# A change to a kernel

A Trainium2 kernel in raw Bass for eight cores. Each change is traced through the code before it is run; then its result is given, and at the end why.

## The inputs

From the reference program:

~~~python
D_MODEL = 1024
BATCH = 8
SEQ = 4096
DEPTH = 1
HEAD_DIM = 64
DIL_GROUPS = ((128, 1), (512, 4), (2048, 16))
DIL_HEADS = 4
DIL_WIDTH = len(DIL_GROUPS) * DIL_HEADS * HEAD_DIM
DIL_OUT = DIL_HEADS * HEAD_DIM
SWA_Q_HEADS = 16
SWA_KV_HEADS = 2
SWA_REP = SWA_Q_HEADS // SWA_KV_HEADS
SWA_WINDOW = 128
SWA_Q_WIDTH = SWA_Q_HEADS * HEAD_DIM
SWA_KV_WIDTH = SWA_KV_HEADS * HEAD_DIM
N_ALIBI_HEADS = SWA_Q_HEADS + len(DIL_GROUPS) * DIL_HEADS
ATTN_BLOCK = 128
SPLIT_SIZES = (DIL_WIDTH, DIL_WIDTH, DIL_WIDTH, SWA_Q_WIDTH, SWA_KV_WIDTH, SWA_KV_WIDTH, D_MODEL, D_MODEL)
SPLIT_POINTS = tuple(sum(SPLIT_SIZES[:i + 1]) for i in range(len(SPLIT_SIZES) - 1))
IN_COLS = sum(SPLIT_SIZES)
N_EXPERTS = 32
TOP_K = 4
D_FF = 1024
SWIGLU_LIMIT = 7.0
SWIGLU_ALPHA = 1.702
MOE_BLOCK = 128
LN_EPS = 1e-5
DEEPNORM_ALPHA = (2 * DEPTH) ** 0.25
DEEPNORM_BETA = (8 * DEPTH) ** -0.25
NEG_INF = -1e30
def setup_inputs(seed: int = 0) -> dict:
    key = jax.random.key(seed)
    ks = jax.random.split(key, 20)
    f32 = jnp.float32
    beta = DEEPNORM_BETA
    col_scale = jnp.concatenate([
        jnp.ones((2 * DIL_WIDTH,), f32), jnp.full((DIL_WIDTH,), beta, f32),
        jnp.ones((SWA_Q_WIDTH + SWA_KV_WIDTH,), f32), jnp.full((SWA_KV_WIDTH,), beta, f32),
        jnp.ones((2 * D_MODEL,), f32)])
    nrm = lambda k, shape: jax.random.normal(k, shape, f32)
    return {
        "x": nrm(ks[0], (BATCH, SEQ, D_MODEL)),
        "w_in": nrm(ks[1], (DEPTH, D_MODEL, IN_COLS)) * (D_MODEL ** -0.5) * col_scale,
        "sinks": 0.5 * nrm(ks[2], (DEPTH, SWA_Q_HEADS)),
        "w_proj_a": nrm(ks[3], (DEPTH, DIL_OUT, D_MODEL)) * (DIL_OUT ** -0.5),
        "w_proj_b": nrm(ks[4], (DEPTH, SWA_Q_WIDTH, D_MODEL)) * (SWA_Q_WIDTH ** -0.5),
        "w_out": nrm(ks[5], (DEPTH, D_MODEL, D_MODEL)) * (D_MODEL ** -0.5) * beta,
        "ln1_g": 1.0 + 0.05 * nrm(ks[6], (DEPTH, D_MODEL)),
        "ln1_b": 0.02 * nrm(ks[7], (DEPTH, D_MODEL)),
        "router_w": nrm(ks[8], (DEPTH, D_MODEL, N_EXPERTS)) * (D_MODEL ** -0.5),
        "router_b": 0.01 * nrm(ks[9], (DEPTH, N_EXPERTS)),
        "w_gate": nrm(ks[10], (DEPTH, N_EXPERTS, D_MODEL, D_FF)) * (D_MODEL ** -0.5),
        "b_gate": 0.02 * nrm(ks[11], (DEPTH, N_EXPERTS, D_FF)),
        "w_up": nrm(ks[12], (DEPTH, N_EXPERTS, D_MODEL, D_FF)) * (D_MODEL ** -0.5),
        "b_up": 0.02 * nrm(ks[13], (DEPTH, N_EXPERTS, D_FF)),
        "w_down": nrm(ks[14], (DEPTH, N_EXPERTS, D_FF, D_MODEL)) * (D_FF ** -0.5) * beta,
        "b_down": 0.02 * nrm(ks[15], (DEPTH, N_EXPERTS, D_MODEL)),
        "ln2_g": 1.0 + 0.05 * nrm(ks[16], (DEPTH, D_MODEL)),
        "ln2_b": 0.02 * nrm(ks[17], (DEPTH, D_MODEL)),
    }
~~~

## The kernel

This version passes the check below. Parts that the changes do not touch are left out, as marked.

~~~python
import numpy as np
from contextlib import ExitStack
import concourse.bass as bass
import concourse.mybir as mybir
from concourse.bass_utils import run_bass_kernel_spmd
F32 = mybir.dt.float32
BF16 = mybir.dt.bfloat16
I32 = mybir.dt.int32
U32 = mybir.dt.uint32
AF = mybir.ActivationFunctionType
ALU = mybir.AluOpType
AX = mybir.AxisListType
S = 4096
D = 1024
NT = S // 128
NCORES = 8
ALPHA = 2.0 ** 0.25
LN_EPS = 1e-5
NEG = -1.0e30
NE = 32
CAP = 640
NB = CAP // 128
SG = CAP // 2
NSLOT = NE * CAP
# ... lines 25 to 29 left out
def host_consts():
# ... lines 31 to 34 left out
    for m, (maxd, scale) in enumerate(MASKS):
# ... lines 36 to 70 left out
class Own:
    def __init__(self, sem):
        self.sem, self.n = sem, 0
    def mark(self, inst):
        inst.then_inc(self.sem, 1)
        self.n += 1
def build():
    nc = bass.Bass("TRN2", target_bir_lowering=False)
    x = nc.dram_tensor("x", [S, D], F32, kind="ExternalInput").ap()
    w_in = nc.dram_tensor("w_in", [D, IN_COLS], F32, kind="ExternalInput").ap()
# ... lines 81 to 83 left out
    out = nc.dram_tensor("out", [S, D], F32, kind="ExternalOutput").ap()
# ... lines 85 to 87 left out
    wpa_d = nc.dram_tensor("w_proj_a", [256, D], F32, kind="ExternalInput").ap()
    wpb_d = nc.dram_tensor("w_proj_b", [D, D], F32, kind="ExternalInput").ap()
    wo_d = nc.dram_tensor("w_out", [D, D], F32, kind="ExternalInput").ap()
    lnp_d = nc.dram_tensor("lnp", [128, 4 * D], F32, kind="ExternalInput").ap()
    rw_d = nc.dram_tensor("router_w", [D, 32], F32, kind="ExternalInput").ap()
    rb_d = nc.dram_tensor("rb", [128, 32], F32, kind="ExternalInput").ap()
    cst_d = nc.dram_tensor("cst", [128, 320], F32, kind="ExternalInput").ap()
    wgate_d = nc.dram_tensor("w_gate", [32, D, D], F32, kind="ExternalInput").ap()
    wup_d = nc.dram_tensor("w_up", [32, D, D], F32, kind="ExternalInput").ap()
    wdown_d = nc.dram_tensor("w_down", [32, D, D], F32, kind="ExternalInput").ap()
    bgu_d = nc.dram_tensor("bgu", [128, 512], F32, kind="ExternalInput").ap()
    bdn_d = nc.dram_tensor("b_down", [32, D], F32, kind="ExternalInput").ap()
    y32_d = nc.dram_tensor("y32_scratch", [S, D], F32, kind="ExternalOutput").ap()
    xs_d = nc.dram_tensor("xs_scratch", [NSLOT, D], BF16, kind="ExternalOutput").ap()
    ys_d = nc.dram_tensor("ys_scratch", [NSLOT + 128, D], BF16, kind="ExternalOutput").ap()
    gs_d = nc.dram_tensor("gs_scratch", [NSLOT, 1], F32, kind="ExternalOutput").ap()
    gT_d = nc.dram_tensor("gT_scratch", [32, S], F32, kind="ExternalOutput").ap()
    es = ExitStack()
    with es:
        def sb(name, shape, dt, st=es):
            return st.enter_context(nc.sbuf_tensor("sb_" + name, shape, dt))
        def ps(name, shape, dt, st=es):
            return st.enter_context(nc.psum_tensor("ps_" + name, shape, dt))
        def sem(name):
            return es.enter_context(nc.semaphore(name))
# ... lines 113 to 119 left out
        idx_all = sb("idx_all", [128, NT * 4], I32)
        gate_all = sb("gate_all", [128, NT * 4], F32)
        cst = sb("cst", [128, 320], F32)
        utri, ones_f, iota_e, ebase = cst[:, 0:128], cst[:, 128:256], cst[:, 256:288], cst[:, 288:320]
        W0 = sb("W0", [128, 8192], BF16)
        OT0 = sb("OT0", [128, 5120], BF16)
        XM = sb("XM", [128, 36864], BF16)
        xm = XM[:].rearrange("p (c t) -> p c t", c=8)
        xT, mT = xm[:, :, 512:S + 512], xm[:, :, 0:S]
        v_own = Own(sem("v_own"))
# ... lines 130 to 132 left out
        with ExitStack() as p1:
            negd = sb("negd", [128, 4, 256], F32, p1)
            QT = [sb("QT%d" % i, [128, S + 128], BF16, p1) for i in range(2)]
            KT = [sb("KT0", [128, S], BF16, p1), OT0]
            V = [sb("V%d" % i, [128, NT, 2, 65], BF16, p1) for i in range(2)]
            wq = [sb("wq%d" % i, [128, 8, 128], BF16, p1) for i in range(2)]
            wk = [sb("wk%d" % i, [128, 8, 128], BF16, p1) for i in range(2)]
            wv = [sb("wv%d" % i, [128, 8, 128], BF16, p1) for i in range(2)]
            bias = [sb("bias%d" % i, [128, 2, 512], F32, p1) for i in range(2)]
            tmp = [sb("tmp%d" % i, [128, 2, 512], F32, p1) for i in range(2)]
            PT = [sb("PT%d" % i, [128, 2, 512], BF16, p1) for i in range(4)]
            ob = [sb("ob%d" % i, [128, 4, 2, 64], BF16, p1) for i in range(2)]
            raw = [sb("raw%d" % i, [128, 2, 2, 65], F32, p1) for i in range(3)]
            den = [sb("den%d" % i, [128, 2, 2], F32, p1) for i in range(2)]
            minus = sb("minus", [128, 4, 2], F32, p1)
            with ExitStack() as p0:
                xb = [sb("xb%d" % i, [128, 4, D], BF16, p0) for i in range(2)]
                pst = [ps("pst%d" % i, [128, 1024], BF16, p0) for i in range(4)]
            nd = [sb("nd%d" % i, [128, 4, 3, 2, 65], F32, p1) for i in range(2)]
            oc = [sb("oc%d" % i, [128, 4, 2, 64], BF16, p1) for i in range(2)]
            pS = [ps("pS%d" % i, [128, 2, 512], F32, p1) for i in range(2)]
            pj = [ps("pj%d" % i, [128, 512], F32, p1) for i in range(2)]
            pO = [ps("pO%d" % i, [128, 2, 2, 65], F32, p1) for i in range(2)]
# ... lines 156 to 171 left out
        def sp_1(e):
# ... lines 173 to 175 left out
            for u in range(NU):
# ... lines 177 to 189 left out
                elif g > 0:
                    i = nd - 1
                    r = DIL[g]
                    nbs = NT // r
# ... lines 194 to 202 left out
        def pool_1(e):
# ... lines 204 to 224 left out
            def bias_of(j):
# ... lines 226 to 228 left out
                for h in range(2):
                    for kb in range(2):
                        m = e.tensor_scalar(out=bias[j % 2][:, h, kb * 256:(kb + 1) * 256], in0=negd[:, g, :],
                                            scalar1=float(slopes_of(g, p)[h]), scalar2=None, op0=ALU.mult)
                m.then_inc(s1_bias, 1)
            def sums_in(i):
                pp, t = i // 8, i % 8
                if i == 0:
                    e.wait_ge(s0_tr, NT)
# ... lines 238 to 244 left out
            def combine(i):
# ... lines 246 to 248 left out
                p_own.mark(e.tensor_tensor(out=b[:, :, 0, :, :], in0=b[:, :, 0, :, :], in1=b[:, :, 1, :, :], op=ALU.add))
                e.wait_ge(p_own.sem, p_own.n)
                p_own.mark(e.tensor_tensor(out=b[:, :, 0, :, :], in0=b[:, :, 0, :, :], in1=b[:, :, 2, :, :], op=ALU.add))
# ... lines 252 to 254 left out
                p_own.mark(e.tensor_tensor(out=b[:, :, 0, :, 64], in0=b[:, :, 0, :, 64], in1=minus[:], op=ALU.pow))
                e.wait_ge(p_own.sem, p_own.n)
                p_own.mark(e.tensor_tensor(out=oc[i % 2][:], in0=b[:, :, 0, :, 0:64],
# ... lines 258 to 263 left out
            p_own.mark(e.memset(minus[:], -1.0))
# ... lines 265 to 297 left out
        def pe_1(e):
# ... lines 299 to 308 left out
            def group(n):
# ... lines 310 to 329 left out
                else:
                    r = 1 if j < 0 else DIL[JOBS[j][0]]
                    nbs = NT // r
# ... lines 333 to 352 left out
            def values(u):
                j, t = u // 16, u % 16
                g = JOBS[j][0]
                nbs = NT // DIL[g]
# ... lines 357 to 399 left out
        def place_of(n):
# ... lines 401 to 406 left out
            dst = QT[j % 2] if kind == "Q" else KT[d]
            if r == 1:
                return dst[:, tg * 512:(tg + 1) * 512], pj[n % 2][:]
            w = 512 // r
            return (dst[:, 0:S].rearrange("p (r m) -> p r m", r=r)[:, :, tg * w:(tg + 1) * w],
                    pj[n % 2][:].rearrange("p (m r) -> p r m", r=r))
        def act_1(e):
            def take(n):
                e.wait_ge(s1_pj, n + 1)
                dst, src = place_of(n)
                e.copy(out=dst, in_=src).then_inc(s1_pja, 1)
# ... lines 418 to 449 left out
        def dve_1(e):
            def take(n):
                e.wait_ge(s1_pj, n + 1)
                dst, src = place_of(n)
                e.tensor_copy(out=dst, in_=src).then_inc(s1_pjv, 1)
            def turned(tg):
                for k in (1, 3):
                    i = tg * 4 + k
                    e.wait_ge(s0_tr, i + 1)
                    e.tensor_copy(out=xT[:, :, i * 128:(i + 1) * 128], in_=pst[k][:].rearrange("p (c t) -> p c t", c=8)).then_inc(s0_ev, 1)
            def result(u):
                p, t = JOBS[u // 16][1], u % 16
                ns = outs(u)[1]
                i = (ns - 1) // 2
                b = u % 2
                e.wait_ge(s1_pv, u + 1)
                v_own.mark(e.tensor_tensor(out=den[b][:], in0=pO[b][:, :, :, 64],
                                           in1=esink[:, p, :].unsqueeze(1).to_broadcast([128, 2, 2]), op=ALU.add))
                e.wait_ge(v_own.sem, v_own.n)
                v_own.mark(e.reciprocal(out=den[b][:], in_=den[b][:]))
                e.wait_ge(v_own.sem, v_own.n)
                if i >= 2 and t % 2 == 0:
                    e.wait_ge(d_ob[i % 2], 16 * (i // 2))
                e.tensor_tensor(out=ob[i % 2][:, t % 2 * 2:t % 2 * 2 + 2, :, :], in0=pO[b][:, :, :, 0:64],
                                in1=den[b][:].unsqueeze(3).to_broadcast([128, 2, 2, 64]), op=ALU.mult).then_inc(s1_ov, 1)
            e.wait_ge(d_ident, 16)
            e.tensor_copy(out=identb[:], in_=ident[:]).then_inc(s1_set, 1)
            turned(0)
            for tg in range(8):
                if tg + 1 < 8:
                    turned(tg + 1)
                for n in range(3 * tg, 3 * tg + 3):
                    if not by_act(n):
                        take(n)
            e.wait_ge(s1_esink, 1)
            for u in range(NU + 2):
                if u < NU:
                    j = u // 16
                    w = width(JOBS[j][0])
                    if u % 16 == 0:
                        e.wait_ge(s1_bias, j + 1)
                    e.wait_ge(s1_sc, u + 1)
                    if u >= 2:
                        e.wait_ge(s1_exp, u - 1)
                    e.tensor_tensor(out=tmp[u % 2][:, :, 0:w], in0=pS[u % 2][:, :, 0:w], in1=bias[j % 2][:, :, 0:w],
                                    op=ALU.add).then_inc(s1_add, 1)
                    for n in groups_at(u):
                        if not by_act(n):
                            take(n)
                if u >= 2 and JOBS[(u - 2) // 16][0] == 0:
                    result(u - 2)
        NSL = 8 * NT // 4
        pW = ExitStack()
        W = [W0] + [sb("W%d" % i, [128, 8192], BF16, pW) for i in range(1, 5)]
        def quarter(q, kind):
            n = 3 * q + kind
            w, m = (0, n) if n < 3 else (1 + (n - 3) // 4, (n - 3) % 4)
            return W[w][:, m * 2048:(m + 1) * 2048].rearrange("p (c f) -> p c f", c=8)
        wga, wgb, wpb = [[quarter(q, kind) for q in range(4)] for kind in range(3)]
        wpa = W0[:, 6144:8192].rearrange("p (c f) -> p c f", c=2)
        wo = W[4][:].rearrange("p (c f) -> p c f", c=8)
        oT = [OT0[:].rearrange("p (c t) -> p c t", c=10), W[3][:, 2048:7168].rearrange("p (c t) -> p c t", c=10)]
        NYB = 3
        with ExitStack() as p2:
            rw = sb("rw", [128, 8, 32], F32, p2)
            rb = sb("rb", [128, 32], F32, p2)
            ln1 = sb("ln1", [128, 2, 1024], F32, p2)
            sa = sb("sa", [128, 512], F32, p2)
            sb_ = sb("sb", [128, 512], F32, p2)
            xz = [sb("xz%d" % i, [128, D], F32, p2) for i in range(4)]
            ybf = [W[3][:, 7168:8192]] + [sb("ybf%d" % i, [128, D], BF16, p2)[:] for i in range(1, NYB)]
            yT = sb("yT", [128, 8, 128], F32, p2)
            stats = sb("stats", [128, 12], F32, p2)
            mv = [sb("mv%d" % i, [128, 4], F32, p2) for i in range(2)]
            nhalf = sb("nhalf", [128, 1], F32, p2)
            lg = sb("lg", [128, 32], F32, p2)
            top8 = sb("top8", [128, 8], F32, p2)
            idx8 = sb("idx8", [128, 8], U32, p2)
            idxf = [sb("idxf%d" % i, [128, 4], F32, p2) for i in range(2)]
            mask = sb("mask", [128, 32], F32, p2)
            slotf = sb("slotf", [128, 32], F32, p2)
            ovf = sb("ovf", [128, 32], F32, p2)
            lim = sb("lim", [128, 32], F32, p2)
            CNT = sb("CNT", [128, 32], F32, p2)
            oh = sb("oh", [128, 4, 4, 32], F32, p2)
            j4 = sb("j4", [128, 4, 32], F32, p2)
            gd = sb("gd", [128, 4, 32], F32, p2)
            gts = oh[0:32, :, :, :].rearrange("p t k x -> p (t k x)")
            slotk = sb("slotk", [128, 4, 4], F32, p2)
            okk = sb("okk", [128, 4, 4], F32, p2)
            e16 = sb("e16", [128, 4, 4], F32, p2)
            s4 = sb("s4", [128, 4], F32, p2)
            GA, GB, PA, PB, Z0, Z1, TB, CL = [ps("B%d" % i, [128, 512], F32, p2) for i in range(8)]
        d_c2, d_wpa, d_wo2 = sem("d_c2"), sem("d_wpa"), sem("d_wo2")
        d_w2 = [sem("d_w2_%d" % i) for i in range(4)]
        d_oT = [sem("d_oT%d" % i) for i in range(2)]
        d_x2 = [sem("d_x2_%d" % i) for i in range(4)]
        d_y32 = [sem("d_y32_%d" % i) for i in range(4)]
        d_xs2 = [sem("d_xs2_%d" % i) for i in range(NYB)]
        d_gs2, d_gts = sem("d_gs2"), sem("d_gts")
        s2_ga, s2_gb, s2_pa, s2_pb, s2_o, s2_rt, s2_lg, s2_ps, s2_gt = (sem("s2_" + n) for n in (
            "ga", "gb", "pa", "pb", "o", "rt", "lg", "ps", "gt"))
        s2_sa, s2_sb, s2_yTe, s2_yb, s2_e, s2_gts = (sem("s2_" + n) for n in ("sa", "sb", "yTe", "yb", "e", "gts"))
        s2_ma, s2_mb, s2_z, s2_var, s2_y, s2_mask, s2_dif, s2_clr, s2_idx, s2_gate, s2_gd = (sem("s2_" + n) for n in (
# ... lines 554 to 559 left out
        def tile_at(s, first):
            t = s - first
            return t // 2 if t >= 0 and t % 2 == 0 and t // 2 < NT else None
# ... lines 563 to 574 left out
        def pool_2w(e):
            for q in range(1, 4):
                quarter_in(e, q)
            for hf in range(2):
                hs = slice(hf * 512, (hf + 1) * 512)
# ... lines 580 to 589 left out
        def sp_2(e):
# ... lines 591 to 597 left out
            for s in range(NSLOTS):
# ... lines 599 to 602 left out
                if T is not None:
                    e.wait_ge(s2_y, T + 1)
                    e.dma_start(out=y32_d[T * 128:(T + 1) * 128, :], in_=xz[T % 4][:]).then_inc(d_y32[T % 4], 16)
                T = tile_at(s, 5)
                if T is not None:
                    x_in2(T)
                k = group_at(s, GT_AT)
                if k is not None:
                    e.wait_ge(s2_gts, k + 1)
                    e.dma_start(out=gT_d[:, k * 512:(k + 1) * 512], in_=gts).then_inc(d_gts, 16)
# ... lines 613 to 615 left out
        def pe_2(e):
# ... lines 617 to 640 left out
            def output(t):
                T, hf = t // 2, t % 2
# ... lines 643 to 648 left out
                for dc in range(8):
                    m = e.matmul(out=(Z0, Z1)[hf][:], lhsT=mT[:, dc, T * 128:(T + 1) * 128], rhs=wo[:, dc, hf * 512:(hf + 1) * 512],
                                 start=(dc == 0), stop=(dc == 7))
                m.then_inc(s2_o, 1)
            def router_tr(t):
                T, hf = t // 2, t % 2
                if hf == 0:
# ... lines 656 to 659 left out
                if k is not None:
                    e.wait_ge(s2_gts, k + 1)
                for c4 in range(4):
                    c = hf * 4 + c4
# ... lines 664 to 676 left out
            def gates_tr(k):
                e.wait_ge(s2_gd, k + 1)
                e.wait_ge(s2_yTe, min(8 * k + GT_AT - Y_AT, 2 * NT))
# ... lines 680 to 682 left out
            for s in range(NSLOTS):
# ... lines 684 to 686 left out
                if k is not None:
# ... lines 688 to 690 left out
                if 0 <= s - 8 < 2 * NT:
                    output(s - 8)
                T = tile_at(s, LOGITS_AT)
                if T is not None:
                    logits(T)
                if 0 <= s - Y_AT < 2 * NT:
                    router_tr(s - Y_AT)
                T = tile_at(s, POS_AT)
                if T is not None:
                    pos(T)
        def act_2(e):
            for s in range(NSLOTS):
                k = group_at(s, GT_AT)
                if k is not None:
# ... lines 705 to 708 left out
                if s < NSL:
                    for bank, done, dst, mine in ((GA, s2_ga, sa, s2_sa), (GB, s2_gb, sb_, s2_sb)):
# ... lines 711 to 713 left out
                        e.activation(out=dst[:], in_=bank[:], func=AF.Sigmoid).then_inc(mine, 1)
                t = s - Y_AT
                if 0 <= t < 2 * NT:
                    T, hf = t // 2, t % 2
                    e.wait_ge(s2_rt, t + 1)
                    if T >= 1 and hf == 0:
                        e.wait_ge(s2_lg, T)
                    e.copy(out=yT[:, hf * 4:(hf + 1) * 4, :], in_=TB[:].rearrange("p (c t) -> p c t", c=4)).then_inc(s2_yTe, 1)
                T = tile_at(s, CAST_AT)
                if T is not None:
# ... lines 724 to 727 left out
                if k is not None:
                    e.wait_ge(s2_dif, k + 1)
                    e.activation(out=e16[:], in_=e16[:], func=AF.Exp).then_inc(s2_e, 1)
        def dve_2(e):
            def own(inst):
                v_own.mark(inst)
                e.wait_ge(v_own.sem, v_own.n)
# ... lines 735 to 738 left out
            def choose(T):
                e.wait_ge(s2_lg, T + 1)
                own(e.tensor_tensor(out=lg[:], in0=CL[:, 0:32], in1=rb[:], op=ALU.add))
                own(e.max(out=top8[:], in_=lg[:]))
                e.tensor_scalar(out=mask[:], in0=lg[:], scalar1=top8[:, 3:4], scalar2=None, op0=ALU.is_ge).then_inc(s2_mask, 1)
                own(e.max_index(out=idx8[:], in_max=top8[:], in_values=lg[:]))
                own(e.tensor_copy(out=idxf[T % 2][:], in_=idx8[:, 0:4]))
                d = e.tensor_scalar(out=e16[:, T % 4, :], in0=top8[:, 0:4], scalar1=top8[:, 0:1], scalar2=None, op0=ALU.subtract)
                if T % 4 == 3:
                    d.then_inc(s2_dif, 1)
            def positions(T):
                e.wait_ge(s2_ps, T + 1)
                e.tensor_tensor(out=slotf[:], in0=CL[:, 32:64], in1=CNT[:], op=ALU.add)
                own(e.tensor_tensor(out=CNT[:], in0=CL[:, 64:96], in1=CNT[:], op=ALU.add))
                e.tensor_tensor(out=ovf[:], in0=slotf[:], in1=lim[:], op=ALU.is_ge).then_inc(s2_clr, 1)
            def place(T):
# ... lines 755 to 757 left out
                own(e.scalar_tensor_tensor(out=slotf[:], in0=ovf[:], scalar=1.0e6, in1=slotf[:], op0=ALU.mult, op1=ALU.add))
                own(e.tensor_tensor(out=oh[:, T % 4, :, :], in0=iota_e.unsqueeze(1).to_broadcast([128, 4, 32]),
                                    in1=idxf[T % 2][:].unsqueeze(2).to_broadcast([128, 4, 32]), op=ALU.is_equal))
                own(e.tensor_tensor(out=j4[:], in0=oh[:, T % 4, :, :], in1=slotf[:].unsqueeze(1).to_broadcast([128, 4, 32]), op=ALU.mult))
                own(e.reduce_sum(out=slotk[:, T % 4, :], in_=j4[:], axis=AX.X))
                e.tensor_scalar(out=idx_all[:, T * 4:(T + 1) * 4], in0=slotk[:, T % 4, :], scalar1=float(NSLOT), scalar2=None,
                                op0=ALU.min).then_inc(s2_idx, 1)
            def gates(k):
                ga = gate_all[:, k * 16:(k + 1) * 16].rearrange("p (t k) -> p t k", t=4)
                e.wait_ge(s2_e, k + 1)
                own(e.reduce_sum(out=s4[:], in_=e16[:], axis=AX.X))
                own(e.reciprocal(out=s4[:], in_=s4[:]))
                own(e.tensor_tensor(out=e16[:], in0=e16[:], in1=s4[:].unsqueeze(2).to_broadcast([128, 4, 4]), op=ALU.mult))
                own(e.tensor_scalar(out=okk[:], in0=slotk[:], scalar1=float(NSLOT), scalar2=None, op0=ALU.is_lt))
                e.tensor_tensor(out=ga, in0=e16[:], in1=okk[:], op=ALU.mult).then_inc(s2_gate, 1)
                e.wait_ge(s2_gate, k + 1)
                own(e.tensor_tensor(out=oh[:], in0=oh[:], in1=ga.unsqueeze(3).to_broadcast([128, 4, 4, 32]), op=ALU.mult))
# ... lines 775 to 777 left out
            def residual(t):
                T, hf = t // 2, t % 2
                hs = slice(hf * 512, (hf + 1) * 512)
                if hf == 0:
                    e.wait_ge(d_x2[T % 4], 16 * (T // 4 + 1))
                e.wait_ge(s2_o, t + 1)
                e.scalar_tensor_tensor(out=xz[T % 4][:, hs], in0=xz[T % 4][:, hs], scalar=float(ALPHA), in1=(Z0, Z1)[hf][:],
                                       op0=ALU.mult, op1=ALU.add).then_inc(s2_z, 1)
            def norm(T):
# ... lines 787 to 789 left out
                own(e.bn_stats(out=stats[:, 6:12], in_=z[:, 512:1024]))
                own(e.bn_aggr(out=m[:, 0:2], in_=stats[:, 0:12]))
                e.tensor_scalar(out=m[:, 2:3], in0=m[:, 1:2], scalar1=LN_EPS, scalar2=None, op0=ALU.add).then_inc(s2_var, 1)
                own(e.scalar_tensor_tensor(out=z[:], in0=z[:], scalar=m[:, 0:1], in1=ln1[:, 0, :],
                                           op0=ALU.subtract, op1=ALU.mult))
            for s in range(NSLOTS):
                if s == 8:
                    e.wait_ge(d_c2, 16 * 4)
                    e.tensor_copy(out=CNT[:], in_=ebase)
                    own(e.tensor_scalar(out=lim[:], in0=ebase, scalar1=float(CAP), scalar2=None, op0=ALU.add))
                Tp = tile_at(s, PLACE_AT)
                if Tp is not None:
                    positions(Tp)
                T = tile_at(s, POS_AT)
                if T is not None:
# ... lines 805 to 810 left out
                if T is not None:
# ... lines 812 to 817 left out
                if 0 <= t < 2 * NT:
# ... lines 819 to 821 left out
                if Tp is not None:
                    place(Tp)
                k = group_at(s, GATE_AT)
                if k is not None:
                    gates(k)
        def weights_out(e, n):
            e.wait_ge(s2_gate, n // 16 + 1)
            e.indirect_dma_start(
                out=gs_d[:, :], out_offset=bass.IndirectOffsetOnAxis(ap=idx_all[:, n:n + 1], axis=0),
                in_=gate_all[:, n:n + 1], in_offset=None, bounds_check=BC[0], oob_is_err=False).then_inc(d_gs2, 16)
        BC = []
        def pool_2(e):
# ... lines 834 to 836 left out
            p_own.mark(e.memset(nhalf[:], -0.5))
            e.wait_ge(p_own.sem, p_own.n)
            sent = 0
            for s in range(NSLOTS):
                T = tile_at(s, Y_AT)
                if T is not None:
# ... lines 843 to 848 left out
                                    op=ALU.add).then_inc(s2_add, 1)
                T = tile_at(s, PLACE_AT + 1)
                if T is not None:
                    e.wait_ge(s2_idx, T + 1)
                    e.wait_ge(s2_yb, T + 1)
                    for k in range(4):
                        e.indirect_dma_start(
                            out=xs_d[:, :], out_offset=bass.IndirectOffsetOnAxis(ap=idx_all[:, T * 4 + k:T * 4 + k + 1], axis=0),
                            in_=ybf[T % NYB], in_offset=None, bounds_check=bc, oob_is_err=False).then_inc(d_xs2[T % NYB], 16)
                elif s > GT_AT:
                    while sent < min(SENT, 2 * (s - GT_AT + 1)):
                        weights_out(e, sent)
                        sent += 1
                if s in (NSL - 6, NSL - 4, NSL - 2, NSL):
                    e.wait_ge(s2_pb, s)
                    if s == NSL - 6:
                        load(e, 0, wgt, wgate_d, d_wg, 0)
                    elif s == NSL - 4:
                        load(e, 0, wup, wup_d, d_wu, 0)
                    elif s == NSL - 2:
                        load(e, 0, wup, wup_d, d_wu, 1)
                    else:
                        load(e, 0, wgt, wgate_d, d_wg, 1)
            for hf in range(2):
                load(e, 0, wdn, wdown_d, d_wd, hf)
            for i in range(NYB):
                e.wait_ge(d_xs2[i], 64 * len(range(i, NT, NYB)))
        def pool_2e(e):
            for n in range(SENT, 4 * NT):
                weights_out(e, n)
        with ExitStack() as p4:
            W.append(sb("W5", [128, 8192], BF16, p4))
            bgu = sb("bgu", [128, 512], F32, p4)
            zrow = sb("zrow", [128, D], BF16, p4)
            gsl = [sb("gsl%d" % i, [128, NB], F32, p4) for i in range(3)]
            gtt = [sb("gtt%d" % i, [128, SG], F32, p4) for i in range(2)]
            sgm = [sb("sgm%d" % i, [128, SG], F32, p4) for i in range(2)]
            ubt = [sb("ubt%d" % i, [128, SG], F32, p4) for i in range(2)]
            ysb = [sb("ysb%d" % i, [128, D], BF16, p4) for i in range(4)]
            pT = [ps("pT%d" % i, [128, 1024], BF16, p4) for i in range(2)]
            pG = [ps("pG%d" % i, [128, 512], F32, p4) for i in range(2)]
            pU = [ps("pU%d" % i, [128, 512], F32, p4) for i in range(2)]
            pY = [ps("pY%d" % i, [128, 512], F32, p4) for i in range(2)]
        wgt, wup, wdn = ([W[i][:].rearrange("p (c f) -> p c f", c=8) for i in two] for two in ((0, 3), (1, 5), (2, 4)))
        xsT = [XM[:, i * 5120:(i + 1) * 5120].rearrange("p (c t) -> p c t", c=8) for i in range(2)]
        xs = [XM[:, i * 5120:(i + 1) * 5120].rearrange("p (n d) -> p n d", n=NB) for i in (2, 3)]
        hT = XM[:, 4 * 5120:5 * 5120].rearrange("p (c t) -> p c t", c=8)
# ... lines 896 to 910 stand in the diff
        def load2(e, e_, dst, src, d):
            load(e, e_, dst, src, d, 0)
            load(e, e_, dst, src, d, 1)
        def sp_3(e):
            e.dma_start(out=bgu[:], in_=bgu_d).then_inc(d_bgu, 16)
# ... lines 916 to 948 stand in the diff
                    e.dma_start(out=ys_d[n * 128:(n + 1) * 128, :], in_=ysb[n % 4][:]).then_inc(d_ys[n % 4], 16)
            for i in range(4):
                e.wait_ge(d_ys[i], 16 * (NE * NB // 4))
# ... lines 952 to 958 stand in the diff
                    e.wait_ge(s3_Te, n - 1)
                for dc in range(8):
# ... lines 961 to 972 stand in the diff
                    ss, q = slice(sgi * SG, (sgi + 1) * SG), e_ * 16 + n
                    if q >= 2:
                        e.wait_ge(s3_gt, q - 1)
                    for dc in range(8):
                        m = e.matmul(out=pG[n % 2][:, 0:SG], lhsT=wgt[par][:, dc, fc * 128:(fc + 1) * 128],
                                     rhs=xsT[par][:, dc, ss], start=(dc == 0), stop=(dc == 7))
                    m.then_inc(s3_G, 1)
                    if n == 0:
                        e.wait_ge(d_wu[par], 32 * (e_ // 2 + 1))
                    if q >= 2:
                        e.wait_ge(s3_ub, q - 1)
                    for dc in range(8):
                        m = e.matmul(out=pU[n % 2][:, 0:SG], lhsT=wup[par][:, dc, fc * 128:(fc + 1) * 128],
                                     rhs=xsT[par][:, dc, ss], start=(dc == 0), stop=(dc == 7))
                    m.then_inc(s3_U, 1)
                    if n in TURN_AT and e_ + 1 < NE:
                        turn(e_ + 1, TURN_AT.index(n))
                e.wait_ge(d_wd[par], 32 * (e_ // 2 + 1))
                for blk in range(NB):
                    n = e_ * NB + blk
                    e.wait_ge(s3_h, e_ * 16 + (8 if blk < 2 else 16))
                    for hf in range(2):
                        if n >= 1:
                            e.wait_ge(s3_ya, 2 * n - 1 + hf)
                        for fc in range(8):
                            m = e.matmul(out=pY[hf][:], lhsT=hT[:, fc, blk * 128:(blk + 1) * 128],
                                         rhs=wdn[par][:, fc, hf * 512:(hf + 1) * 512], start=(fc == 0), stop=(fc == 7))
# ... lines 1000 to 1012 stand in the diff
                    q = e_ * 16 + n
                    e.wait_ge(s3_gt, q + 1)
                    if q >= 2:
                        e.wait_ge(s3_gs, q - 1)
                    e.activation(out=sgm[n % 2][:], in_=gtt[n % 2][:], func=AF.Sigmoid, scale=1.702).then_inc(s3_sg, 1)
                    if n in TURN_AT and e_ + 1 < NE:
                        turned(e_ + 1, TURN_AT.index(n))
                e.wait_ge(d_gsl[e_ % 3], 16 * (e_ // 3 + 1))
                for blk in range(NB):
                    n = e_ * NB + blk
                    if n >= 4:
                        e.wait_ge(d_ys[n % 4], 16 * (n // 4))
                    for hf in range(2):
                        e.wait_ge(s3_Y, 2 * n + 1 + hf)
                        e.activation(out=ysb[n % 4][:, hf * 512:(hf + 1) * 512], in_=pY[hf][:], func=AF.Copy,
                                     scale=gsl[e_ % 3][:, blk:blk + 1]).then_inc(s3_ya, 1)
        def dve_3(e):
            def product(q):
                n = q % 16
                sgi, fc = n // 8, n % 8
                e.wait_ge(s3_gs, q + 1)
                e.wait_ge(s3_ub, q + 1)
                if q >= 16 and n == 0:
# ... lines 1036 to 1041 stand in the diff
            e.wait_ge(v_own.sem, v_own.n)
            for e_ in range(NE):
                for n in range(17):
                    q = e_ * 16 + n
                    if n < 16:
                        col = e_ * 8 + n % 8
                        e.wait_ge(s3_G, q + 1)
                        if q >= 2:
                            e.wait_ge(s3_h, q - 1)
                        e.tensor_scalar(out=gtt[n % 2][:], in0=pG[n % 2][:, 0:SG], scalar1=bgu[:, col:col + 1], scalar2=7.0,
                                        op0=ALU.add, op1=ALU.min).then_inc(s3_gt, 1)
                        e.wait_ge(s3_U, q + 1)
                        e.tensor_scalar(out=ubt[n % 2][:], in0=pU[n % 2][:, 0:SG], scalar1=bgu[:, 256 + col:257 + col],
# ... lines 1055 to 1060 stand in the diff
            load2(e, 1, wdn, wdown_d, d_wd)
            for e_ in range(NE):
                for n in range(16):
                    q = e_ * 16 + n
                    e.wait_ge(s3_sg, q + 1)
                    e.tensor_tensor(out=gtt[n % 2][:], in0=gtt[n % 2][:], in1=sgm[n % 2][:], op=ALU.mult).then_inc(s3_gs, 1)
                    if n == 2 and 1 <= e_ < NE - 1:
                        e.wait_ge(s3_Y, e_ * NB * 2)
                        load2(e, e_ + 1, wdn, wdown_d, d_wd)
                if e_ + 2 < NE:
                    e.wait_ge(s3_U, (e_ + 1) * 16)
                    load2(e, e_ + 2, wgt, wgate_d, d_wg)
# ... lines 1073 to 1079 stand in the diff
            ot = [sb("ot%d" % i, [128, D], F32, p5) for i in range(2)]
            stats2 = sb("stats2", [128, 12], F32, p5)
# ... lines 1082 to 1099 stand in the diff
                    e.wait_ge(s4_o, j + 1)
                    e.dma_start(out=out[j * 128:(j + 1) * 128, :], in_=ot[j % 2][:]).then_inc(d_out[j % 2], 16)
            for i in range(2):
                e.wait_ge(d_out[i], 16 * 16)
        def pool_4(e):
# ... lines 1105 to 1130 stand in the diff
                v_own.mark(inst)
                e.wait_ge(v_own.sem, v_own.n)
            def finish(i):
                mv = mv2[i % 2]
                e.wait_ge(s4_sq, i + 1)
                if i >= 1:
                    e.wait_ge(s4_o, i)
                e.reciprocal(out=mv[:, 2:3], in_=mv[:, 3:4])
                own(e.scalar_tensor_tensor(out=tn[:], in0=z2[i % 2][:], scalar=mv[:, 0:1], in1=ln2[:, 0, :],
                                           op0=ALU.subtract, op1=ALU.mult))
                if i >= 2:
                    e.wait_ge(d_out[i % 2], 16 * (i // 2))
                e.scalar_tensor_tensor(out=ot[i % 2][:], in0=tn[:], scalar=mv[:, 2:3], in1=ln2[:, 1, :],
                                       op0=ALU.mult, op1=ALU.add).then_inc(s4_o, 1)
            e.wait_ge(d_ln2, 16)
# ... lines 1146 to 1153 stand in the diff
                own(e.bn_stats(out=stats2[:, 6:12], in_=z2[i % 2][:, 512:1024]))
                own(e.bn_aggr(out=mv[:, 0:2], in_=stats2[:, 0:12]))
                e.tensor_scalar(out=mv[:, 2:3], in0=mv[:, 1:2], scalar1=LN_EPS, scalar2=None, op0=ALU.add).then_inc(s4_var, 1)
                if i >= 1:
                    finish(i - 1)
            finish(NT - 1)
        def act_4(e):
            for i in range(NT):
                mv = mv2[i % 2]
                e.wait_ge(s4_var, i + 1)
                e.activation(out=mv[:, 3:4], in_=mv[:, 2:3], func=AF.Sqrt).then_inc(s4_sq, 1)
        def tensor(e):
            pe_1(e)
            barrier(e, 1)
            pe_2(e)
            barrier(e, 2)
            pe_3(e)
            barrier(e, 3)
            pe_4(e)
        def scalar(e):
            act_1(e)
            barrier(e, 1)
            act_2(e)
            barrier(e, 2)
            act_3(e)
            barrier(e, 3)
            act_4(e)
        def vector(e):
            dve_1(e)
            barrier(e, 1)
            dve_2(e)
            barrier(e, 2)
            dve_3(e)
            barrier(e, 3)
            dve_4(e)
        def gpsimd(e):
            pool_1(e)
            barrier(e, 1)
            pool_2w(e)
            pool_2(e)
            barrier(e, 2)
            pool_2e(e)
            pool_3(e)
            barrier(e, 3)
            pool_4(e)
        def sync(e):
            sp_1(e)
# ... lines 1201 to 1207 left out
        block = es.enter_context(nc.Block())
# ... lines 1209 to 1215 left out
def kernel(**inputs):
# ... lines 1217 to 1224 left out
    lnp = np.concatenate([np.broadcast_to(f(k)[None, :], (128, D)) for k in ("ln1_g", "ln1_b", "ln2_g", "ln2_b")], axis=1)
# ... lines 1226 to 1232 left out
    cst[:, 288:320] = (np.arange(32, dtype=np.float32) * CAP)[None, :]
# ... lines 1234 to 1245 left out
~~~

## The check

Each version is built for the chip and then run in the instruction-level simulator with its race detector on. The run must end, and the outputs must be finite and agree with the reference within bounds. A version can fail by a data race, a semaphore race, a deadlock, NaN or inf, wrong values, a read of memory that it has not written, or a refusal by the build. The simulator fills memory that was never written with NaN and refuses most reads of bytes that still belong to an earlier tile. The race detector takes semaphore waits and drains, with what follows from them, as order. Queue order serves between TensorE's matmuls and transposes, except in the row-tile case below; on another engine it does not order a compute instruction's write after an earlier compute instruction's read, whatever the distance. It also counts as data races, when nothing orders them, two engines on one PSUM bank and 32-partition quadrant, reads included; two matmuls from different row tiles of one tiling mode into one bank and quadrant; and two Pool instructions in which different Q7 cores both read or both write the same 16 partitions, the cores being counted from each operand's start partition. A wait on an engine's compute instruction covers its earlier compute instructions. Most reads of SBUF or PSUM bytes last written under another tensor's name are refused, padding included.

## Change 1, to the kernel above

~~~diff
--- before.py
+++ after.py
@@ -896,15 +896,18 @@
         d_bgu, d_zrow = sem("d_bgu"), sem("d_zrow")
         d_wg, d_wu, d_wd = ([sem("d_%s%d" % (n, i)) for i in range(2)] for n in ("wg", "wu", "wd"))
         d_xs = [sem("d_xs%d" % i) for i in range(2)]
-        d_xsT = [sem("d_xsT%d" % i) for i in range(2)]
         d_gsl = [sem("d_gsl%d" % i) for i in range(3)]
         d_ys = [sem("d_ys%d" % i) for i in range(4)]
         s3_T, s3_Te, s3_G, s3_U, s3_Y = sem("s3_T"), sem("s3_Te"), sem("s3_G"), sem("s3_U"), sem("s3_Y")
         s3_gt, s3_sg, s3_ub, s3_gs, s3_h = (sem("s3_" + n) for n in ("gt", "sg", "ub", "gs", "h"))
         s3_ya, s3_zr = sem("s3_ya"), sem("s3_zr")
-        TURN_AT = (2, 7, 12)
-        NTB = len(TURN_AT)
-        TB0 = NTB * 128
+        d_whole, s3_split, d_yrA = sem("d_whole"), sem("s3_split"), sem("d_yrA")
+        G1, G2 = XM[0:96, 25600:29696], XM[0:96, 29696:33792]
+        B1, B2 = XM[0:96, 33792:34816], XM[0:96, 34816:35840]
+        whole, rest = XM[0:96, 35840:36864].bitcast(F32), OT0[0:96, 4096:5120].bitcast(F32)
+        yrA = [W[i][:].bitcast(F32).rearrange("p (n d) -> p n d", n=4) for i in range(3)]
+        NYA = 4 * len(yrA)
+        TURN_AT = (2, 5, 8, 11, 14)
         def load(e, e_, dst, src, d, hf):
             e.dma_start(out=dst[e_ % 2][:, hf * 4:(hf + 1) * 4, :],
                         in_=src[e_].rearrange("(dc p) f -> p dc f", p=128)[:, hf * 4:(hf + 1) * 4, :]).then_inc(d[e_ % 2], 16)
@@ -916,33 +919,35 @@
             def rows_in(e_):
                 r0 = e_ * CAP
                 if e_ >= 2:
-                    e.wait_ge(s3_T, (e_ - 1) * NTB)
-                e.dma_start(out=xs[e_ % 2][:, 0:NTB, :], in_=xs_d[r0:r0 + TB0, :].rearrange("(n p) d -> p n d", p=128)).then_inc(d_xs[e_ % 2], 16)
+                    e.wait_ge(s3_T, (e_ - 1) * NB)
+                e.dma_start(out=xs[e_ % 2], in_=xs_d[r0:r0 + CAP, :].rearrange("(n p) d -> p n d", p=128)).then_inc(d_xs[e_ % 2], 16)
                 if e_ == 0:
                     e.wait_ge(d_gs2, 64 * NT)
                 if e_ >= 3:
                     e.wait_ge(s3_ya, 2 * (e_ - 2) * NB)
                 e.dma_start(out=gsl[e_ % 3][:], in_=gs_d[r0:r0 + CAP, :].rearrange("(n p) o -> p (n o)", p=128),
                             allow_slow_non_contiguous=True).then_inc(d_gsl[e_ % 3], 16)
-            def columns_in(e_):
-                if e_ >= 2:
-                    e.wait_ge(s3_U, (e_ - 1) * 16)
-                e.dma_start_transpose(out=xsT[e_ % 2][:, :, TB0:CAP], in_=xs_d[e_ * CAP + TB0:(e_ + 1) * CAP, :]).then_inc(d_xsT[e_ % 2], 16)
-            columns_in(0)
             rows_in(0)
             rows_in(1)
-            columns_in(1)
             e.wait_ge(s3_zr, 1)
             e.dma_start(out=ys_d[NSLOT:NSLOT + 128, :], in_=zrow[:]).then_inc(d_zrow, 16)
             for e_ in range(NE):
-                if 1 <= e_ < NE - 1:
-                    columns_in(e_ + 1)
                 if e_ + 2 < NE:
                     rows_in(e_ + 2)
                 if e_ == 2:
                     e.dma_start(out=ln2.rearrange("p a d -> p (a d)"), in_=lnp_d[:, 2048:4096]).then_inc(d_ln2, 16)
-                    e.dma_start(out=bdn, in_=bdn_d).then_inc(d_bdn, 16)
-                    e.dma_start(out=gT, in_=gT_d).then_inc(d_bdn, 16)
+                c = e_ - 2
+                if 0 <= c < 10:
+                    if c >= 1:
+                        e.wait_ge(s3_split, c)
+                    src = bdn_d[:, c * 512:(c + 1) * 512] if c < 2 else gT_d[:, (c - 2) * 512:(c - 1) * 512]
+                    for k in range(3):
+                        e.dma_start(out=whole[32 * k:32 * k + 32, :], in_=src).then_inc(d_whole, 16)
+                if e_ == NE - 1:
+                    e.wait_ge(s3_U, (NE - 1) * 16)
+                    e.wait_ge(s3_Y, (NE - 1) * NB * 2)
+                    for i, dst in enumerate(yrA):
+                        e.dma_start(out=dst, in_=y32_d[i * 512:(i + 1) * 512, :].rearrange("(n p) d -> p n d", p=128)).then_inc(d_yrA, 16)
                 for blk in range(NB):
                     n = e_ * NB + blk
                     e.wait_ge(s3_ya, 2 * n + 2)
@@ -952,7 +957,7 @@
             e.wait_ge(d_zrow, 16)
         def pe_3(e):
             def turn(e_, blk):
-                n = e_ * NTB + blk
+                n = e_ * NB + blk
                 if blk == 0:
                     e.wait_ge(d_xs[e_ % 2], 16 * (e_ // 2 + 1))
                 if n >= 2:
@@ -961,12 +966,11 @@
                     m = e.transpose(out=pT[n % 2][:, dc * 128:(dc + 1) * 128],
                                     in_=xs[e_ % 2][:, blk, dc * 128:(dc + 1) * 128], identity=identb[:])
                 m.then_inc(s3_T, 1)
-            for blk in range(NTB):
+            for blk in range(NB):
                 turn(0, blk)
             for e_ in range(NE):
                 par = e_ % 2
-                e.wait_ge(s3_Te, (e_ + 1) * NTB)
-                e.wait_ge(d_xsT[par], 16 * (e_ // 2 + 1))
+                e.wait_ge(s3_Te, (e_ + 1) * NB)
                 e.wait_ge(d_wg[par], 32 * (e_ // 2 + 1))
                 for n in range(16):
                     sgi, fc = n // 8, n % 8
@@ -1000,13 +1004,13 @@
                         m.then_inc(s3_Y, 1)
         def act_3(e):
             def turned(e_, blk):
-                n = e_ * NTB + blk
+                n = e_ * NB + blk
                 e.wait_ge(s3_T, n + 1)
                 if e_ >= 2 and blk == 0:
                     e.wait_ge(s3_U, (e_ - 1) * 16)
                 e.copy(out=xsT[e_ % 2][:, :, blk * 128:(blk + 1) * 128],
                        in_=pT[n % 2][:].rearrange("p (c t) -> p c t", c=8)).then_inc(s3_Te, 1)
-            for blk in range(NTB):
+            for blk in range(NB):
                 turned(0, blk)
             for e_ in range(NE):
                 for n in range(16):
@@ -1036,6 +1040,26 @@
                     e.wait_ge(s3_Y, (q // 16) * NB * 2)
                 e.scalar_tensor_tensor(out=hT[:, fc, sgi * SG:(sgi + 1) * SG], in0=ubt[q % 2][:], scalar=-6.0,
                                        in1=gtt[q % 2][:], op0=ALU.max, op1=ALU.mult).then_inc(s3_h, 1)
+            def own(inst):
+                v_own.mark(inst)
+                e.wait_ge(v_own.sem, v_own.n)
+            def split(c):
+                e.wait_ge(d_whole, 48 * (c + 1))
+                if c < 2:
+                    p1, p2 = B1[:, c * 512:(c + 1) * 512], B2[:, c * 512:(c + 1) * 512]
+                    own(e.tensor_copy(out=p2, in_=whole))
+                    e.tensor_copy(out=p1[0:32, :], in_=p2[0:32, :])
+                    own(e.tensor_tensor(out=rest, in0=whole, in1=p2, op=ALU.subtract))
+                    own(e.tensor_copy(out=p1[32:96, :], in_=rest[32:96, :]))
+                    e.tensor_copy(out=p2[32:64, :], in_=p1[32:64, :])
+                    e.tensor_tensor(out=p1[64:96, :], in0=rest[64:96, :], in1=p1[64:96, :], op=ALU.subtract).then_inc(s3_split, 1)
+                else:
+                    p1, p2 = G1[:, (c - 2) * 512:(c - 1) * 512], G2[:, (c - 2) * 512:(c - 1) * 512]
+                    own(e.tensor_copy(out=p1, in_=whole))
+                    own(e.tensor_tensor(out=rest, in0=whole, in1=p1, op=ALU.subtract))
+                    own(e.tensor_copy(out=p2, in_=rest))
+                    e.tensor_tensor(out=p2[64:96, :], in0=rest[64:96, :], in1=p2[64:96, :], op=ALU.subtract).then_inc(s3_split, 1)
+                e.wait_ge(s3_split, c + 1)
             e.memset(zrow[:], 0.0).then_inc(s3_zr, 1)
             e.wait_ge(d_bgu, 16)
             v_own.mark(e.tensor_scalar(out=bgu[:, 256:512], in0=bgu[:, 256:512], scalar1=1.0, scalar2=None, op0=ALU.add))
@@ -1055,6 +1079,8 @@
                                         scalar2=8.0, op0=ALU.add, op1=ALU.min).then_inc(s3_ub, 1)
                     if n >= 1:
                         product(q - 1)
+                if 0 <= e_ - 2 < 10:
+                    split(e_ - 2)
         def pool_3(e):
             load2(e, 1, wgt, wgate_d, d_wg)
             load2(e, 1, wup, wup_d, d_wu)
@@ -1073,7 +1099,8 @@
                     load2(e, e_ + 2, wup, wup_d, d_wu)
         pW.close()
         with ExitStack() as p5:
-            G = [sb("G%d" % i, [128, 4, D], BF16, p5) for i in range(3)]
+            kept = [sb("kept%d" % i, [128, 8192], BF16, p5) for i in range(1, 3)]
+            G = [sb("G%d" % i, [128, 4, D], BF16, p5) for i in range(4)]
             yr = [sb("yr%d" % i, [128, D], F32, p5) for i in range(3)]
             z2 = [sb("z2_%d" % i, [128, D], F32, p5) for i in range(2)]
             tn = sb("tn", [128, D], F32, p5)
@@ -1082,18 +1109,21 @@
             mv2 = [sb("mv2_%d" % i, [128, 4], F32, p5) for i in range(2)]
             pZ = [ps("pZ%d" % i, [128, 1024], F32, p5) for i in range(2)]
         ln2 = OT0[:, 0:4096].bitcast(F32).rearrange("p (a d) -> p a d", a=2)
-        gT = XM[0:32, 25600:33792].bitcast(F32)
-        bdn = XM[0:32, 33792:35840].bitcast(F32)
-        d_ln2, d_bdn = sem("d_ln2"), sem("d_bdn")
+        d_ln2 = sem("d_ln2")
         d_yr = [sem("d_yr%d" % i) for i in range(3)]
-        d_G = [sem("d_G%d" % i) for i in range(3)]
+        d_G = [sem("d_G%d" % i) for i in range(4)]
+        def y_of(i):
+            if i < NYA:
+                return (W0, kept[0], kept[1])[i // 4][:].bitcast(F32)[:, i % 4 * 1024:(i % 4 + 1) * 1024]
+            return yr[i % 3][:]
         d_out = [sem("d_out%d" % i) for i in range(2)]
         s4_sum, s4_z, s4_var, s4_sq, s4_o = (sem("s4_" + n) for n in ("sum", "z", "var", "sqrt", "o"))
         def sp_4(e):
+            for i in range(NYA, NYA + 3):
+                e.dma_start(out=yr[i % 3][:], in_=y32_d[i * 128:(i + 1) * 128, :]).then_inc(d_yr[i % 3], 16)
             for i in range(NT + 2):
-                if i < NT:
-                    if i >= 3:
-                        e.wait_ge(s4_z, i - 2)
+                if NYA + 3 <= i < NT:
+                    e.wait_ge(s4_z, i - 2)
                     e.dma_start(out=yr[i % 3][:], in_=y32_d[i * 128:(i + 1) * 128, :]).then_inc(d_yr[i % 3], 16)
                 if i >= 2:
                     j = i - 2
@@ -1105,26 +1135,27 @@
             bz = e.alloc_register("bz")
             e.reg_mov(bz, NSLOT)
             for i in range(NT):
-                if i >= 3:
-                    e.wait_ge(s4_sum, i - 2)
+                if i >= 4:
+                    e.wait_ge(s4_sum, i - 3)
                 for k in range(4):
                     e.indirect_dma_start(
-                        out=G[i % 3][:, k, :], out_offset=None, in_=ys_d[:, :],
+                        out=G[i % 4][:, k, :], out_offset=None, in_=ys_d[:, :],
                         in_offset=bass.IndirectOffsetOnAxis(ap=idx_all[:, i * 4 + k:i * 4 + k + 1], axis=0),
-                        bounds_check=bz, oob_is_err=False).then_inc(d_G[i % 3], 16)
+                        bounds_check=bz, oob_is_err=False).then_inc(d_G[i % 4], 16)
         def pe_4(e):
-            e.wait_ge(d_bdn, 32)
+            e.wait_ge(s3_split, 10)
             for i in range(NT):
                 if i >= 2:
                     e.wait_ge(s4_z, i - 1)
                 for hf in range(2):
-                    e.matmul(out=pZ[i % 2][:, hf * 512:(hf + 1) * 512], lhsT=gT[:, i * 128:(i + 1) * 128],
-                             rhs=bdn[:, hf * 512:(hf + 1) * 512], start=True, stop=False)
+                    for tab, b in ((G1, B1), (G2, B2)):
+                        e.matmul(out=pZ[i % 2][:, hf * 512:(hf + 1) * 512], lhsT=tab[:, i * 128:(i + 1) * 128],
+                                 rhs=b[:, hf * 512:(hf + 1) * 512], start=(tab is G1), stop=False)
                     if hf == 0:
-                        e.wait_ge(d_G[i % 3], 64 * (i // 3 + 1))
+                        e.wait_ge(d_G[i % 4], 64 * (i // 4 + 1))
                     for k in range(4):
                         m = e.matmul(out=pZ[i % 2][:, hf * 512:(hf + 1) * 512], lhsT=identb[:],
-                                     rhs=G[i % 3][:, k, hf * 512:(hf + 1) * 512], start=False, stop=(k == 3))
+                                     rhs=G[i % 4][:, k, hf * 512:(hf + 1) * 512], start=False, stop=(k == 3))
                 m.then_inc(s4_sum, 1)
         def dve_4(e):
             def own(inst):
@@ -1146,8 +1177,11 @@
             for i in range(NT):
                 mv = mv2[i % 2]
                 e.wait_ge(s4_sum, i + 1)
-                e.wait_ge(d_yr[i % 3], 16 * (i // 3 + 1))
-                e.scalar_tensor_tensor(out=z2[i % 2][:], in0=yr[i % 3][:], scalar=float(ALPHA), in1=pZ[i % 2][:],
+                if i < NYA:
+                    e.wait_ge(d_yrA, 16 * 3)
+                else:
+                    e.wait_ge(d_yr[i % 3], 16 * ((i - NYA) // 3 + 1))
+                e.scalar_tensor_tensor(out=z2[i % 2][:], in0=y_of(i), scalar=float(ALPHA), in1=pZ[i % 2][:],
                                        op0=ALU.mult, op1=ALU.add).then_inc(s4_z, 1)
                 e.wait_ge(s4_z, i + 1)
                 e.bn_stats(out=stats2[:, 0:6], in_=z2[i % 2][:, 0:512])
~~~

### Trace

1. Hunks in order.
 - Names: drops `d_xsT`, `NTB` and `TB0`. Adds `d_whole`, `s3_split`, `d_yrA`, tables `G1`, `G2`, `B1`, `B2`, `whole` in XM, `rest` in OT0, and `yrA` over W0 to W2. `TURN_AT` gets five entries.
 - sp_3: whole-block `rows_in`, no DMA transposes, ten triple loads of `whole`, and three y32 loads at the last expert.
 - pe_3 and act_3: five turns per expert.
 - dve_3: `own` and `split`, called after experts 2 to 11.
 - p5: `kept` x2, G x4.
 - Phase 4: `y_of`, `d_G` x4, K=96 bf16 matmuls in place of fp32 ones, and new yr counts.

2. XM layout. xsT takes columns 0:10240, xs takes 10240:20480 and hT takes 20480:25600. G1 is 25600:29696, G2 ends at 33792, B1 at 34816, B2 at 35840 and `whole` at 36864, the end of XM. `whole` has 1024 bf16, so 512 fp32. `rest` is OT0 4096:5120, clear of ln2 at 0:4096. Nothing overlaps.

3. Do five turns per expert keep the counts? `turn` uses `n = e_ * NB + blk`, and PE waits `s3_Te >= (e_ + 1) * NB`. Five turns for expert 0 precede the loop, and five more come at n = 2, 5, 8, 11, 14. `rows_in(2)` waits `s3_T >= 5`, which is all of expert 0. For the last expert, `rows_in(31)` waits 150, reached after expert 29's turns. The transpose of block n waits `s3_Te >= n - 1`, so its pT buffer is free.
 For xsT reuse, `turned(2, 0)` waits `s3_U >= 16`, so expert 0's products are finished. The old `d_xsT` waits leave with their DMAs, and every column of xsT is now written by ACT. The counts close.

4. Can `whole` be overwritten too early? For c=0 (expert 2), three DMAs raise `d_whole` to 48, and split(0) waits `48 * (c + 1)` = 48. For c=1, SP first waits `s3_split >= 1`; for c=9 (expert 11) it waits 9 and DVE waits 480. Only one group of three is in flight at a time, and only the full sum is awaited, so the Trainium skill's warning about partial DMA counts does not apply.
 Is there a cycle? SP issues group c at the start of expert c+2, before that expert's output waits. DVE splits after that expert's 17 trips. SP's wait for split c-1 at expert c+2 comes after `rows_in(c + 4)`, so xs is not held up. No cycle.

5. Are the split tables right? For c<2, `p2 = bf16(whole)` (b1) on 96 partitions, p1[0:32] gets b1, and `rest = whole - p2`. Then p1[32:96] gets b2, p2[32:64] gets b2, and p1[64:96] gets rest - b2 = b3. B1 is thus (b1, b2, b3) and B2 is (b1, b2, b1). For c>=2, G1 holds g1 in all three parts and G2 is (g2, g2, g3).
 The product is g1(b1+b2+b3) + g2(b1+b2) + g3·b1, close to the fp32 product. Columns: c=0..1 gives B columns 0:1024 and c=2..9 gives G columns 0:4096.

6. Is split ordered on the DVE? The Trainium skill says the DRAIN does not make a same-engine read-after-write safe. Each dependent read follows an `own(...)`, which marks and waits. The unmarked p1[0:32] copy reads p2 after such a wait. The write of p2[32:64] follows the awaited `rest` subtraction that read p2, and the next awaited instruction covers the unmarked copy. `e.wait_ge(s3_split, c + 1)` closes each call before `rest` is rewritten. Two-input instructions have both inputs starting at partition 0, or both at 64.
 One operand, `p1[32:96, :]`, starts at partition 32 and spans 64 partitions. The Trainium skill does not say whether such a span is allowed, so a refusal there stays possible and unproved.

7. Are W0 to W2 free when `yrA` is loaded at `e_ == 31`? Even experts use W0 (gate), W1 (up) and W2 (down); odd ones use W3, W5 and W4. Expert 30 is the last even one. `s3_U >= 31 * 16` ends its gate and up reads, and `s3_Y >= 310` ends its down reads. Pool's last loads are for expert 31, into the odd buffers. The DMA writes are ordered after the reads.

8. Space in p5: kept 32768, G 32768, yr 12288, z2 8192, tn 4096 and ot 8192 make 98304 bytes per partition, plus small tensors. The large persistent tensors are W0 16384, OT0 10240 and XM 73728, which is 100352, with cst, idx_all and gate_all 2304. That is about 201 thousand bytes, against about 208 KiB usable. Lines 113 to 119 are left out, but about 12000 bytes remain.

9. Phase 4 counts. The pool reuses G[i % 4] at i=4 after `s4_sum >= 1`, and PE waits `64 * (i // 4 + 1)`; for i=31 that is 512, eight uses of four DMAs. yr: tiles 12, 13 and 14 are loaded first, into yr[0], yr[1], yr[2]. At i=15 SP waits `s4_z >= 13`, so tile 12 has been consumed. DVE waits 16 for tile 12 and 32 for tile 15. In pe_4, `start` is true only for G1 of each bank, and the other five matmuls accumulate. PE's `s3_split >= 10` covers all tables. These close.

10. Who writes what `y_of(i)` reads? The writer is `e.dma_start(out=dst, in_=y32_d[...]).then_inc(d_yrA, 16)`, with dst views of `W[0]`, `W[1]`, `W[2]`. Their names are sb_W0, sb_W1 and sb_W2. The reader in dve_4 takes `(W0, kept[0], kept[1])[i // 4]`. For i=0..3 the tensor is W0, under the same name. For i=4..7 it is `kept[0]`, created as `sb("kept%d" % i, ...)` after `pW.close()`, named sb_kept1.

11. Does anything write sb_kept1 or sb_kept2? p5 creates them, `y_of` reads them, and no printed line writes them. The design relies on kept1 and kept2 taking the addresses of W1 and W2, the first tensors of pW, once pW is closed. If they do, tile 4 reads bytes last written under sb_W1, which the check refuses by name. If they land elsewhere, the bytes were never written under that name either. Either way the read is bad.
 `e.wait_ge(d_yrA, 16 * 3)` gives order in time but does not change the owner of the bytes.

12. Is the read reached? Tile 4 of dve_4 comes after all of phase 3 and four good tiles. Steps 3 to 9 found no race or cycle that ends the run sooner. W0 avoids the problem because it lives in the outer stack for the whole kernel.

13. Weighing. The refused read of `kept[0]` at tile 4 is certain on every schedule. A build refusal of the 64-partition operand at partition 32 would come sooner, but nothing printed establishes it. The forecast is a read of memory still holding another tensor's data, at the `scalar_tensor_tensor` of tile 4 in phase 4.

Verdict before the run: it reads memory that it has not written, or goes out of bounds (chance of passing: 8 in 100).

### Result

The version was refused by the build.

~~~text
AssertionError: TensorCopy input 0 (sb_OT0) accesses 64 partitions starting at partition 32; an SBUF/PSUM operand of a non-DMA instruction must start at partition 0 (up to 128 partitions), 64 (up to 64) or 32 or 96 (up to 32)
  line 1245, in build: block.vector(vector)
  line 1220, in vector: dve_3(e)
  line 1083, in dve_3: split(e_ - 2)
  line 1053, in split: own(e.tensor_copy(out=p1[32:96, :], in_=rest[32:96, :]))
~~~

## Trying a fix

Step 6 named the operand but left its legality open; the message settles it. Input 0 of the TensorCopy is `rest[32:96, :]` in sb_OT0: 96 - 32 = 64 partitions from partition 32, where at most 32 may start. The output `p1[32:96, :]` has the same span. The added copy of b2 in `split` set it off. It has to reach both parts as two legal copies; widening it to partition 0 would overwrite b1. The other printed operands of `split` start at 0 with 96 or 32 partitions, or at 32 or 64 with 32. A second fault waits behind it, found by steps 10 and 11: `y_of` reads sb_kept1 and sb_kept2, while the y32 DMAs write sb_W1 and sb_W2. The reader needs the writer's handles; kept must still reserve the space.

~~~diff
--- before.py
+++ after.py
@@ -1051,5 +1051,6 @@
                     e.tensor_copy(out=p1[0:32, :], in_=p2[0:32, :])
                     own(e.tensor_tensor(out=rest, in0=whole, in1=p2, op=ALU.subtract))
-                    own(e.tensor_copy(out=p1[32:96, :], in_=rest[32:96, :]))
+                    e.tensor_copy(out=p1[32:64, :], in_=rest[32:64, :])
+                    own(e.tensor_copy(out=p1[64:96, :], in_=rest[64:96, :]))
                     e.tensor_copy(out=p2[32:64, :], in_=p1[32:64, :])
                     e.tensor_tensor(out=p1[64:96, :], in0=rest[64:96, :], in1=p1[64:96, :], op=ALU.subtract).then_inc(s3_split, 1)
@@ -1115,5 +1116,5 @@
         def y_of(i):
             if i < NYA:
-                return (W0, kept[0], kept[1])[i // 4][:].bitcast(F32)[:, i % 4 * 1024:(i % 4 + 1) * 1024]
+                return W[i // 4][:].bitcast(F32)[:, i % 4 * 1024:(i % 4 + 1) * 1024]
             return yr[i % 3][:]
         d_out = [sem("d_out%d" % i) for i in range(2)]
~~~

Each copy now covers 32 partitions from a legal start, and the wait on the second also covers the first before either part is read. `y_of` reads through the handles that wrote the bytes. The tables, counts and space stay the same. What remains is whether kept1 and kept2 really take the addresses of W1 and W2, so that G does not overwrite them, and whether the fourth and fifth blocks hold unwritten rows. A pass is likelier than not. Chance of passing: 77 in 100.

The patched version passed the check.

The pass (not run on a chip) confirms the two 32-partition copies, which cure the refused span. It gives up none of the change: `split` emits one more copy, with no added wait. It also shows that reading through `W[i // 4]` is accepted while `kept` holds the space. No run tested that hunk alone, so the "second fault" rests on the check's rule. If kept1 and kept2 take the addresses of W1 and W2, as the design intends, that hunk changes only the tensor name that the check sees: a chip would read the same bytes with or without it.

## Why change 1 failed

The deciding rule is the builder's own, printed in the message: for a non-DMA instruction, an SBUF or PSUM operand's start partition limits how many partitions it may cover. It applies while instructions are emitted, at the first `split`, so no schedule matters. Before the change there was no `split`: `bdn` and `gT` were loaded by DMA and read by fp32 matmuls from partition 0 over 32 partitions, so no printed line there came near the limit.

On a chip. The build refuses this version, so no program exists and nothing reaches a chip.

The trace in hindsight. Step 6 found the deciding instruction, but it counted one operand where there are two, and it named the output where the message names the input, which has the same span: "One operand, `p1[32:96, :]`, starts at partition 32 and spans 64 partitions." It left the question open, and step 13 ranked it below a runtime read although it granted that a build refusal comes sooner. The start and length were printed; the missing piece was the builder's limit on length by start partition.

Steps 10 and 11 raised a second concern: `yrA` is written under W1 and W2, while `y_of` reads `kept[0]` and `kept[1]`, which no printed line writes. By the check's rule that read is refused, but no run shows it: the failing build ended first, and the patched version already reads through `W[i // 4]`.

Step 13's claim that the refused read is "certain on every schedule" is false for this version, and so is the forecast drawn from it, since the build never finishes and tile 4 is never run.

To carry over. When a change slices compute operands by partition, write down start and length for each input and output and compare them with the builder's limit: start 0 up to 128, start 64 up to 64, start 32 or 96 up to 32. A build refusal precedes any fault in the run.
